# A change to a kernel

A Trainium2 kernel in Tile. Each change is traced through the code before it is run; then its result is given, and at the end why.

## The inputs

From the reference program:

~~~python
D_MODEL = 2048
BATCH = 1
SEQ = 512
DEPTH = 1
MIX_WIDTH = D_MODEL
CONV_WIDTH = D_MODEL // 2
CONV_K = 3
ATTN_WIDTH = MIX_WIDTH - CONV_WIDTH
DIFF_HEAD_DIM = 64
N_DIFF_HEADS = ATTN_WIDTH // (2 * DIFF_HEAD_DIM)
DIFF_V_DIM = 2 * DIFF_HEAD_DIM
Q_BLOCK = 128
ROPE_THETA = 10000.0
NORM_EPS = 1e-6
SUBLN_EPS = 1e-5
N_KEYS = 128
N_EXPERTS = N_KEYS * N_KEYS
PEER_HEADS = 8
PEER_KEY_DIM = 256
PEER_HALF = PEER_KEY_DIM // 2
PEER_TOPK = 16
PEER_BLOCK = 128
N_ADA = 6
IN_COLS = 3 * CONV_WIDTH + 3 * ATTN_WIDTH
kernel_name = "hymba_shortconv_diffattn_peer_adaln"
_drawn_inputs = setup_inputs
def setup_inputs(seed: int = 0) -> dict:
    key = jax.random.key(seed)
    ks = jax.random.split(key, 24)
    f32 = jnp.float32
    nrm = lambda k, shape, std: jax.random.normal(k, shape, f32) * std
    gain = lambda k, shape: 1.0 + 0.02 * jax.random.normal(k, shape, f32)
    L, D = DEPTH, D_MODEL
    return {
        "x": nrm(ks[0], (BATCH, SEQ, D), 1.0),
        "c": nrm(ks[1], (BATCH, D), 1.0),
        "positions": jnp.broadcast_to(jnp.arange(SEQ, dtype=jnp.int32), (BATCH, SEQ)),
        "w_ada": nrm(ks[2], (L, D, N_ADA * D), D ** -0.5),
        "b_ada": nrm(ks[3], (L, N_ADA * D), 0.02),
        "norm1_g": gain(ks[4], (L, D)),
        "w_in": nrm(ks[5], (L, D, IN_COLS), D ** -0.5),
        "conv_w": nrm(ks[6], (L, CONV_K, CONV_WIDTH), CONV_K ** -0.5),
        "q_norm_g": gain(ks[7], (L, DIFF_HEAD_DIM)),
        "k_norm_g": gain(ks[8], (L, DIFF_HEAD_DIM)),
        "lambda_q1": nrm(ks[9], (L, DIFF_HEAD_DIM), 0.1),
        "lambda_k1": nrm(ks[10], (L, DIFF_HEAD_DIM), 0.1),
        "lambda_q2": nrm(ks[11], (L, DIFF_HEAD_DIM), 0.1),
        "lambda_k2": nrm(ks[12], (L, DIFF_HEAD_DIM), 0.1),
        "subln_g": gain(ks[13], (L, DIFF_V_DIM)),
        "w_out": nrm(ks[14], (L, MIX_WIDTH, D), MIX_WIDTH ** -0.5),
        "norm2_g": gain(ks[15], (L, D)),
        "w_peer_q": nrm(ks[16], (L, D, PEER_HEADS * PEER_KEY_DIM), D ** -0.5),
        "sub_keys1": nrm(ks[17], (L, N_KEYS, PEER_HALF), PEER_HALF ** -0.5),
        "sub_keys2": nrm(ks[18], (L, N_KEYS, PEER_HALF), PEER_HALF ** -0.5),
        "expert_u": nrm(ks[19], (L, N_EXPERTS, D), D ** -0.5),
        "expert_v": nrm(ks[20], (L, N_EXPERTS, D), PEER_HEADS ** -0.5),
    }
def setup_inputs(seed=0):
    import zlib
    import numpy as np
    out = dict(_drawn_inputs(seed))
    spreads = {}
    factors = {'q_norm_g': 8.0,
     'k_norm_g': 8.0,
     'lambda_q1': 8.0,
     'lambda_k1': 8.0,
     'lambda_q2': 3.508,
     'lambda_k2': 6.457,
     'subln_g': 6.355,
     'norm2_g': 3.893}
    for name, (base, spread) in spreads.items():
        noise = np.random.default_rng([zlib.crc32(name.encode()), seed]).standard_normal(out[name].shape)
        drawn = base * np.exp(spread * noise) if base else spread * noise
        out[name] = __import__('jax').numpy.asarray(drawn.astype(out[name].dtype))
    for name, factor in factors.items():
        out[name] = (out[name] * factor).astype(out[name].dtype)
    return out
~~~

## The kernel

This version passes the check below. Parts that the changes do not touch are left out, as marked.

~~~python
import math
from contextlib import ExitStack
import numpy as np
import concourse.bass as bass
import concourse.tile as tile
from concourse import mybir
from concourse.masks import make_identity
F32 = mybir.dt.float32
F32R = mybir.dt.float32r
BF16 = mybir.dt.bfloat16
I32 = mybir.dt.int32
U32 = mybir.dt.uint32
AF = mybir.ActivationFunctionType
OP = mybir.AluOpType
AX = mybir.AxisListType
PSUM = bass.MemoryType.PSUM
P = 128
T = 512
D = 2048
KC = D // P
NT = T // P
NH = 8
NEXP = 16384
NK = 128
TOPK = 16
CONV = 1024
NORM_EPS = 1e-6
# ... lines 28 to 36 stand in the diff
def _two_pi_parts():
    rest, parts = 2.0 * math.pi, []
    for _ in range(3):
        e = math.floor(math.log2(rest)) - 7
        c = math.floor(rest / 2.0 ** e) * 2.0 ** e
        parts.append(c)
        rest -= c
    parts.append(float(np.float32(rest)))
# ... lines 45 to 59 stand in the diff
        return bass.AP(tensor=ap.tensor, offset=ap.offset, ap=[[0, P]] + list(ap.ap))
    with ExitStack() as ctx:
# ... lines 62 to 68 stand in the diff
        nc.vector.memset(ones, 1.0)
        eps1 = const.tile([P, 1], F32, name="eps1")
        nc.vector.memset(eps1, NORM_EPS)
        eps2 = const.tile([P, 1], F32, name="eps2")
        nc.vector.memset(eps2, SUBLN_EPS)
        modc = const.tile([P, 6, KC], F32, name="modc")
# ... lines 75 to 77 left out
        a_col = const.tile([P, 2, KC], F32, name="a_col")
        gsub = const.tile([P, 1], F32, name="gsub")
        keysT = const.tile([P, 2, P], F32, name="keysT")
        big_ctx = ctx.enter_context(ExitStack())
        big = big_ctx.enter_context(tc.tile_pool(name="big", bufs=1))
        def big_tile(i):
            return big.tile([P, 2, T], F32R, name=f"big{i}")
        pre = ctx.enter_context(ExitStack())
        psX = pre.enter_context(tc.tile_pool(name="psX", bufs=2, space=PSUM))
        psM = pre.enter_context(tc.tile_pool(name="psM", bufs=4, space=PSUM))
        psS = pre.enter_context(tc.tile_pool(name="psS", bufs=2, space=PSUM))
        gw = pre.enter_context(tc.tile_pool(name="gw", bufs=2))
        wp = pre.enter_context(tc.tile_pool(name="wp", bufs=2))
        def px():
            return psX.tile([P, T], F32, name="px")
        def pm():
            return psM.tile([P, T], F32, name="pm")
        with tc.tile_pool(name="vec", bufs=1) as vec:
# ... lines 96 to 114 left out
            nc.tensor.transpose(t_[:, 0:P], vrow, ident)
            nc.vector.tensor_copy(vcol, t_[:, 0:P])
            nc.vector.tensor_scalar(gsub, ccol[:, 40:41], 1.0 - LAM_INIT, None, op0=OP.mult)
            for i, kk in enumerate((sub_keys1, sub_keys2)):
                kr = vec.tile([P, P], F32, name=f"kr{i}")
                nc.sync.dma_start(kr, kk[0])
# ... lines 121 to 132 stand in the diff
                        nc.vector.tensor_scalar(acc, wt[:, k], s, None, op0=OP.mult)
                    else:
                        nc.vector.scalar_tensor_tensor(acc, wt[:, k], s, acc, op0=OP.mult, op1=OP.add)
            t = px()
            for j in range(4):
                nc.tensor.matmul(t[:, j:j + 1], acc[:, j * P:(j + 1) * P], ones[:, 0:1], start=True, stop=True)
            b0 = sec * KC + cq * 4
            nc.vector.tensor_tensor(out=modc[:, sec, cq * 4:cq * 4 + 4], in0=t[:, 0:4],
                                    in1=vcol[:, b0:b0 + 4], op=OP.add)
        def gain_col(n, sec, cq):
            s = slice(cq * 4, cq * 4 + 4)
# ... lines 144 to 150 stand in the diff
                a = xnp.tile([P, D], F32, name=f"xn{i}")
                nc.sync.dma_start(a, x[i * P:(i + 1) * P, :])
                sq = xt.tile([P, D], F32, name="sq", bufs=1)
                ss = xt.tile([P, 2], F32, name="ss")
# ... lines 155 to 184 stand in the diff
        qt = qkt.enter_context(tc.tile_pool(name="qt", bufs=2))
        qT = qk.tile([P, NH, T], F32, name="qT")
        kT = qk.tile([P, NH, T], F32, name="kT")
        vv = qk.tile([P, NT, CONV], F32, name="vv")
        tab = qk.tile([P, 4, NT, 64], F32, name="tab")
# ... lines 190 to 194 left out
        nc.gpsimd.iota(io, pattern=[[1, P]], base=0, channel_multiplier=-1, allow_small_or_imprecise_dtypes=True)
# ... lines 196 to 226 left out
        for i, l in enumerate((lambda_q1, lambda_q2, lambda_k1, lambda_k2)):
            nc.sync.dma_start(lm[:, i], on_all(l[0]))
        nc.vector.tensor_tensor(out=lm[:, 0:2], in0=lm[:, 0:2], in1=lm[:, 2:4], op=OP.mult)
        le = qt.tile([P, 2], F32, name="le", bufs=1)
        nc.vector.tensor_reduce(le, lm[:, 0:2], axis=AX.X, op=OP.add)
# ... lines 232 to 247 stand in the diff
                continue
            s, hg = divmod(g, 2)
            ss = qt.tile([P, NT, 8], F32, name="qss")
            raws = []
            for i in range(NT):
                r = qt.tile([P, 8, 64], F32, name=f"qraw{i}", bufs=1)
                nc.scalar.activation(r, banks[i].rearrange("p (h d) -> p h d", d=64), AF.Copy)
                sq = qt.tile([P, 8, 64], F32, name="qsq")
# ... lines 256 to 260 left out
            dst = (qT, kT)[s]
            for i in range(NT):
# ... lines 263 to 270 left out
                nc.vector.tensor_tensor(out=r, in0=r, in1=m, op=OP.add)
                t = px()
                rf = r.rearrange("p h d -> p (h d)")
                for h in range(4):
                    nc.tensor.transpose(t[:, h * P:(h + 1) * P], rf[:, h * P:(h + 1) * P], ident)
# ... lines 276 to 284 stand in the diff
            os_ = at.tile([P, 2, NT], F32, name="os_")
            for i in range(NT):
                w = (i + 1) * P
                pr, z = [], at.tile([P, 6], F32, name="z")
                for m in range(2):
                    sp = psS.tile([P, T], F32, name="sp")
# ... lines 291 to 296 left out
                    nc.scalar.activation(p_[:, :w], sp[:, :w], AF.Exp, bias=z[:, m:m + 1],
                                         accum_out=z[:, 2 + m:3 + m])
# ... lines 299 to 313 left out
                sq = at.tile([P, P], F32, name="osq")
                nc.scalar.activation(sq, osb[:, i], AF.Square, accum_out=os_[:, 0, i:i + 1])
            nc.scalar.activation(os_[:, 1], os_[:, 0], AF.Sqrt, bias=eps2, scale=1.0 / P)
            nc.vector.reciprocal(os_[:, 1], os_[:, 1])
            t = px()
            for i in range(NT):
                nc.vector.tensor_scalar(osb[:, i], osb[:, i], os_[:, 1, i:i + 1], None, op0=OP.mult)
# ... lines 321 to 327 stand in the diff
                banks = [pm() for _ in range(2)]
                for kq in range(4):
                    ws = weights(w_in, kq * 512, 4, g * CONV + cp * 256, 256)
                    for k in range(4):
                        kk = kq * 4 + k
                        for n2 in range(2):
                            for n, (a, b) in enumerate(PASSES):
                                nc.tensor.matmul(banks[n2], ws[:, a, k, n2 * P:(n2 + 1) * P], hT[kk][:, b],
                                                 start=(kk == 0 and n == 0), stop=(kk == KC - 1 and n == 2))
                for n2 in range(2):
                    if g == 1:
                        cc = at.tile([P, T], F32, name="cc")
                        nc.scalar.activation(cc, banks[n2], AF.Copy)
                        got.append(cc)
                        continue
                    chn = cp * 2 + n2
                    if g == 2:
                        z = at.tile([P, T + 2], F32, name="cz", bufs=1)
                        nc.vector.memset(z[:, 0:2], 0.0)
                        nc.vector.tensor_tensor(out=z[:, 2:], in0=banks[n2], in1=got[n2], op=OP.mult)
                        y = got[n2]
                        nc.vector.tensor_scalar(y, z[:, 0:T], ccol[:, 16 + chn:17 + chn], None, op0=OP.mult)
                        for j in (1, 2):
                            wc = ccol[:, 16 + j * 8 + chn:17 + j * 8 + chn]
                            nc.vector.scalar_tensor_tensor(y, z[:, j:T + j], wc, y, op0=OP.mult, op1=OP.add)
# ... lines 353 to 391 stand in the diff
                for i in range(NT):
                    nc.tensor.transpose(t[:, i * P:(i + 1) * P], xr[:, i, j * P:(j + 1) * P], ident)
# ... lines 394 to 406 stand in the diff
        rst = x1p.tile([P, T], F32, name="rst")
        nc.scalar.activation(rst, t, AF.Sqrt, bias=eps1, scale=1.0 / D)
# ... lines 409 to 415 stand in the diff
            nc.vector.scalar_tensor_tensor(xs, xs, a_col[:, 1, k:k + 1], rst, op0=OP.mult, op1=OP.mult)
            h2T[k] = big_tile(k)
            sh = modc[:, 3, k:k + 1]
            nc.scalar.activation(h2T[k][:, 0], xs, AF.Identity, bias=sh)
            nc.vector.scalar_tensor_tensor(h2T[k][:, 1], xs, sh, h2T[k][:, 0].bitcast(F32),
# ... lines 421 to 440 stand in the diff
            nc.vector.max_index(out=ix[:, 0:8], in_max=v[:, 0:8], in_values=s)
            nc.vector.max(out=v[:, 8:16], in_=tmp)
            nc.vector.max_index(out=ix[:, 8:16], in_max=v[:, 8:16], in_values=tmp)
        def select(i, hp, s):
            v = tk.tile([P, 2, 2, 16], F32, name="tkv")
# ... lines 446 to 454 left out
            ci = tk.tile([P, 2, NCAND], F32, name="ci")
# ... lines 456 to 464 left out
            for h in range(2):
                hh = hp * 2 + h
                px_ = tk.tile([P, 16], U32, name="tkp")
                pf = tk.tile([P, 16], F32, name="tkpf")
# ... lines 469 to 478 stand in the diff
                ws = weights(w_peer_q, kq * 256, 2, g * 512, 512)
                for k in range(2):
                    kk = kq * 2 + k
                    for j in range(4):
                        for n, (a, b) in enumerate(PASSES):
                            nc.tensor.matmul(banks[j], ws[:, a, k, j * P:(j + 1) * P], h2T[kk][:, b],
                                             start=(kk == 0 and n == 0), stop=(kk == KC - 1 and n == 2))
            qs = []
            for j in range(4):
                q_ = tk.tile([P, T], F32, name=f"pq{j}")
                nc.scalar.activation(q_, banks[j], AF.Copy)
                qs.append(q_)
            for i in range(NT):
                sp = psS.tile([P, T], F32, name="sp")
                for j in range(4):
                    nc.tensor.matmul(sp[:, j * P:(j + 1) * P], qs[j][:, i * P:(i + 1) * P], keysT[:, j % 2],
                                     start=True, stop=True)
# ... lines 496 to 503 stand in the diff
            nc.vector.tensor_copy(mx, gv[:, :, 0])
            nc.vector.tensor_tensor(out=gv, in0=gv, in1=mx[:, :, None].to_broadcast([P, 8, 16]), op=OP.subtract)
            nc.scalar.activation(gv, gv, AF.Exp)
# ... lines 507 to 533 stand in the diff
        psV = ctx.enter_context(tc.tile_pool(name="psV", bufs=4, space=PSUM))
        gp = ctx.enter_context(tc.tile_pool(name="gp", bufs=1))
# ... lines 536 to 631 stand in the diff
                nc.sync.dma_start(ur, expert_u[e * P:(e + 1) * P, hf * 1024:(hf + 1) * 1024])
                for q in range(2):
# ... lines 634 to 651 stand in the diff
                e0 = ch * CH + b2 * 2
                vr = vp.tile([P, 2, 512], F32, name="vr")
                nc.sync.dma_start(vr, expert_v[e0 * P:(e0 + 2) * P, dg * 512:(dg + 1) * 512]
                                  .rearrange("(b p) d -> p b d", p=P))
                vs = vp.tile([P, 2, 2, 512], F32R, name="vs")
                split(vs, vr)
                for bb in range(2):
                    b = b2 * 2 + bb
                    for j in range(4):
                        for n, (a, m) in enumerate(PASSES):
                            nc.tensor.matmul(pv[j][:, :TD], vs[:, a, bb, j * P:(j + 1) * P], W[e0 + bb][:, m],
                                             start=(b == 0 and n == 0), stop=(b == CH - 1 and n == 2))
            for j in range(4):
                k = dg * 4 + j
                if ch == 0:
# ... lines 667 to 710 stand in the diff
_OUTS = [((1, T, D), "float32")]
def kernel(**inputs):
# ... lines 713 to 716 left out
    for name in _INS:
        a = np.ascontiguousarray(inputs[name])
        arrays[f"in_{name}_dram"] = a
        args.append(nc.dram_tensor(f"in_{name}_dram", a.shape, mybir.dt.from_np(a.dtype), kind="ExternalInput").ap())
    for i, (shape, dtype) in enumerate(_OUTS):
        dt = mybir.dt.from_np(np.dtype(dtype))
        args.append(nc.dram_tensor(f"out_{i}_dram", shape, dt, kind="ExternalOutput").ap())
# ... lines 724 to 727 left out
~~~

## The check

Each version is built for the chip and then run in the instruction-level simulator with its race detector on. The run must end, and the outputs must be finite and agree with the reference within bounds. A version can fail by a data race, a semaphore race, a deadlock, NaN or inf, wrong values, a read of memory that it has not written, or a refusal by the build. The simulator fills memory that was never written with NaN and refuses most reads of bytes that still belong to an earlier tile. Tile gives a tile its slot at its first write; tiles of one tag take their slots in the order in which the code first writes them, while other ready work may be reordered; a deadlock over slots is found when the kernel is built. The race detector takes semaphore waits and drains, with what follows from them, as order. Queue order serves between TensorE's matmuls and transposes, except in the row-tile case below; on another engine it does not order a compute instruction's write after an earlier compute instruction's read, whatever the distance. It also counts as data races, when nothing orders them, two engines on one PSUM bank and 32-partition quadrant, reads included; two matmuls from different row tiles of one tiling mode into one bank and quadrant; and two Pool instructions in which different Q7 cores both read or both write the same 16 partitions, the cores being counted from each operand's start partition. A wait on an engine's compute instruction covers its earlier compute instructions. Most reads of SBUF or PSUM bytes last written under another tensor's name are refused, padding included.

## Change 1, to the kernel above

~~~diff
--- before.py
+++ after.py
@@ -28,9 +28,10 @@
 SUBLN_EPS = 1e-5
 THETA = 10000.0
 LAM_INIT = 0.8 - 0.6 * math.exp(0.0)
-TG = 192
+TG = 160
 TD = T - TG
 CH = 8
+GB = 32
 PASSES = ((0, 0), (0, 1), (1, 0))
 CAND = ((0, 2, 16), (2, 4, 8), (4, 8, 4), (8, 16, 1))
 NCAND = 72
@@ -45,15 +46,14 @@
     return parts
 def hymba_peer(tc, x, c, positions, w_ada, b_ada, norm1_g, w_in, conv_w, q_norm_g, k_norm_g,
                lambda_q1, lambda_k1, lambda_q2, lambda_k2, subln_g, w_out, norm2_g,
-               w_peer_q, sub_keys1, sub_keys2, expert_u, expert_v, out, dbg=None):
+               w_peer_q, sub_keys1, sub_keys2, expert_u, expert_v, out):
     nc = tc.nc
-    dbg = dbg or {}
     x, out = x[0], out[0]
     w_ada, w_in, w_out, w_peer_q = w_ada[0], w_in[0], w_out[0], w_peer_q[0]
     expert_u, expert_v = expert_u[0], expert_v[0]
-    def split(dst, src):
+    def split(dst, src, eng=None):
         nc.scalar.activation(dst[:, 0], src, AF.Copy)
-        nc.vector.tensor_tensor(out=dst[:, 1], in0=src, in1=dst[:, 0].bitcast(F32), op=OP.subtract)
+        (eng or nc.vector).tensor_tensor(out=dst[:, 1], in0=src, in1=dst[:, 0].bitcast(F32), op=OP.subtract)
     def rows(ap, n):
         return ap.rearrange("(r c) -> r c", r=n)
     def on_all(ap):
@@ -62,7 +62,9 @@
         const = ctx.enter_context(tc.tile_pool(name="const", bufs=1))
         y_dram = tc.dram_tile([KC, P, T], F32, name="y_dram")
         x1_dram = tc.dram_tile([KC, P, T], F32, name="x1_dram")
-        g_dram = tc.dram_tile([NK, NK, TD], F32, name="g_dram")
+        g_dram = tc.dram_tile([TD // GB, NK, NK, GB], F32, name="g_dram")
+        h_dram = tc.dram_tile([P, D], F32, name="h_dram")
+        a_dram = tc.dram_tile([P, D], F32, name="a_dram")
         ident = const.tile([P, P], F32, name="ident")
         make_identity(nc, ident)
         ones = const.tile([P, P], F32, name="ones")
@@ -121,12 +123,12 @@
                 t_ = px()
                 nc.tensor.transpose(t_[:, 0:P], kr, ident)
                 nc.vector.tensor_copy(keysT[:, i, :], t_[:, 0:P])
-        def ada(sec, cq, eng):
+        def ada(sec, cq):
             acc = gw.tile([P, 512], F32, name="ada_acc")
             c0 = sec * D + cq * 512
             for kq in range(8):
                 wt = gw.tile([P, 2, 512], F32, name="ada_w", bufs=3)
-                eng.dma_start(wt, w_ada[kq * 256:(kq + 1) * 256, c0:c0 + 512].rearrange("(k p) n -> p k n", p=P))
+                nc.sync.dma_start(wt, w_ada[kq * 256:(kq + 1) * 256, c0:c0 + 512].rearrange("(k p) n -> p k n", p=P))
                 for k in range(2):
                     s = scol[:, kq * 2 + k:kq * 2 + k + 1]
                     if kq == 0 and k == 0:
@@ -144,7 +146,22 @@
             nc.vector.scalar_tensor_tensor(a_col[:, n, s], modc[:, sec, s], 1.0,
                                            vcol[:, 96 + n * KC + cq * 4:96 + n * KC + cq * 4 + 4],
                                            op0=OP.add, op1=OP.mult)
+        def weights(w, r0, nk, c0, n):
+            raw = wp.tile([P, nk, n], F32, name="wraw", bufs=4)
+            nc.sync.dma_start(raw, w[r0:r0 + nk * P, c0:c0 + n].rearrange("(k p) n -> p k n", p=P))
+            ws = wp.tile([P, 2, nk, n], F32R, name="wsp", bufs=3)
+            split(ws, raw, nc.gpsimd)
+            return ws
         hT = [None] * KC
+        def qkv_mm(banks, g, kq):
+            ws = weights(w_in, kq * 256, 2, 3 * CONV + g * 512, 512)
+            for k in range(2):
+                kk = kq * 2 + k
+                for i in range(NT):
+                    for n, (a, b) in enumerate(PASSES):
+                        nc.tensor.matmul(banks[i], hT[kk][:, a, i * P:(i + 1) * P], ws[:, b, k],
+                                         start=(kk == 0 and n == 0), stop=(kk == KC - 1 and n == 2))
+        banks0 = [pm() for _ in range(NT)]
         with tc.tile_pool(name="xn", bufs=1) as xnp, tc.tile_pool(name="xt", bufs=2) as xt:
             xn = []
             for i in range(NT):
@@ -155,30 +172,22 @@
                 nc.scalar.activation(sq, a, AF.Square, accum_out=ss[:, 0:1])
                 nc.scalar.activation(ss[:, 1:2], ss[:, 0:1], AF.Sqrt, bias=eps1, scale=1.0 / D)
                 nc.vector.reciprocal(ss[:, 1:2], ss[:, 1:2])
-                nc.vector.tensor_scalar(a, a, ss[:, 1:2], None, op0=OP.mult)
+                nc.scalar.activation(a, a, AF.Copy, scale=ss[:, 1:2])
                 xn.append(a)
             for cq in range(4):
-                ada(0, cq, nc.sync)
-                ada(1, cq, nc.sync)
+                ada(0, cq)
+                ada(1, cq)
                 gain_col(0, 1, cq)
                 for k in range(cq * 4, cq * 4 + 4):
                     t = px()
                     for i in range(NT):
                         nc.tensor.transpose(t[:, i * P:(i + 1) * P], xn[i][:, k * P:(k + 1) * P], ident)
                     h = xt.tile([P, T], F32, name="h")
-                    nc.vector.tensor_scalar(h, t, a_col[:, 0, k:k + 1], modc[:, 0, k:k + 1],
-                                            op0=OP.mult, op1=OP.add)
+                    nc.scalar.activation(h, t, AF.Identity, scale=a_col[:, 0, k:k + 1], bias=modc[:, 0, k:k + 1])
                     hT[k] = big_tile(k)
-                    split(hT[k], h)
-        if "hT" in dbg:
-            for k in range(KC):
-                nc.sync.dma_start(dbg["hT"][k], hT[k].bitcast(F32))
-        def weights(w, r0, nk, c0, n, name="w"):
-            raw = wp.tile([P, nk, n], F32, name="wraw", bufs=4)
-            nc.sync.dma_start(raw, w[r0:r0 + nk * P, c0:c0 + n].rearrange("(k p) n -> p k n", p=P))
-            ws = wp.tile([P, 2, nk, n], F32R, name="wsp", bufs=3)
-            split(ws, raw)
-            return ws
+                    split(hT[k], h, nc.gpsimd)
+                qkv_mm(banks0, 0, 2 * cq)
+                qkv_mm(banks0, 0, 2 * cq + 1)
         att = pre.enter_context(ExitStack())
         qk = att.enter_context(tc.tile_pool(name="qk", bufs=1))
         qkt = att.enter_context(ExitStack())
@@ -232,16 +241,22 @@
         nc.scalar.activation(le, le, AF.Exp)
         nc.vector.tensor_tensor(out=nlam, in0=le[:, 1:2], in1=le[:, 0:1], op=OP.subtract)
         nc.vector.tensor_scalar(nlam, nlam, -LAM_INIT, None, op0=OP.add)
+        later = [(sec, cq) for sec in (2, 3, 4, 5) for cq in range(4)]
+        def ada_later(n):
+            for _ in range(n):
+                if later:
+                    sec, cq = later.pop(0)
+                    ada(sec, cq)
+                    if sec == 4:
+                        gain_col(1, 4, cq)
         for g in range(6):
-            banks = [pm() for _ in range(NT)]
-            for kq in range(8):
-                ws = weights(w_in, kq * 256, 2, 3 * CONV + g * 512, 512)
-                for k in range(2):
-                    kk = kq * 2 + k
-                    for i in range(NT):
-                        for n, (a, b) in enumerate(PASSES):
-                            nc.tensor.matmul(banks[i], hT[kk][:, a, i * P:(i + 1) * P], ws[:, b, k],
-                                             start=(kk == 0 and n == 0), stop=(kk == KC - 1 and n == 2))
+            if g == 0:
+                banks = banks0
+            else:
+                banks = [pm() for _ in range(NT)]
+                for kq in range(8):
+                    qkv_mm(banks, g, kq)
+                ada_later(2)
             if g >= 4:
                 for i in range(NT):
                     nc.scalar.activation(vv[:, i, (g - 4) * 512:(g - 3) * 512], banks[i], AF.Copy)
@@ -276,9 +291,6 @@
                 nc.scalar.activation(dst[:, hg * 4:hg * 4 + 4, i * P:(i + 1) * P],
                                      t.rearrange("p (h t) -> p h t", t=P), AF.Copy)
         qkt.close()
-        if "qT" in dbg:
-            nc.sync.dma_start(dbg["qT"], qT)
-            nc.sync.dma_start(dbg["kT"], kT)
         at = att.enter_context(tc.tile_pool(name="at", bufs=2))
         def head(h):
             osb = at.tile([P, NT, P], F32, name="osb")
@@ -321,7 +333,7 @@
                 nc.tensor.transpose(t[:, i * P:(i + 1) * P], osb[:, i], ident)
             yt = at.tile([P, T], F32, name="yt", bufs=1)
             nc.scalar.activation(yt, t, AF.Copy, scale=gsub)
-            nc.gpsimd.dma_start(y_dram[8 + h], yt)
+            nc.sync.dma_start(y_dram[8 + h], yt)
         def conv(cp):
             got = []
             for g in (1, 2, 0):
@@ -353,39 +365,38 @@
                     else:
                         y = got[n2]
                         nc.vector.tensor_tensor(out=y, in0=banks[n2], in1=y, op=OP.mult)
-                        nc.gpsimd.dma_start(y_dram[chn], y)
+                        nc.sync.dma_start(y_dram[chn], y)
         for cp in range(4):
-            conv(cp)
-            ada(2, cp, nc.gpsimd)
             head(2 * cp)
             head(2 * cp + 1)
+            conv(cp)
+            ada_later(2)
         att.close()
         wo = pre.enter_context(ExitStack())
         x1p = wo.enter_context(tc.tile_pool(name="x1p", bufs=1))
         xw = wo.enter_context(tc.tile_pool(name="xw", bufs=2))
         yT = [None] * KC
-        for k in range(KC):
+        order = list(range(6)) + list(range(8, KC)) + [6, 7]
+        for k in order:
             yr = xw.tile([P, T], F32, name="yr")
             nc.sync.dma_start(yr, y_dram[k])
             yT[k] = big_tile(k)
-            split(yT[k], yr)
+            split(yT[k], yr, nc.gpsimd)
         x1 = []
         sqs = x1p.tile([P, T], F32, name="sqs")
         for dg in range(4):
             xr = xw.tile([P, NT, 512], F32, name="xr")
-            nc.gpsimd.dma_start(xr, x[:, dg * 512:(dg + 1) * 512].rearrange("(i p) d -> p i d", p=P))
+            nc.sync.dma_start(xr, x[:, dg * 512:(dg + 1) * 512].rearrange("(i p) d -> p i d", p=P))
             banks = [pm() for _ in range(4)]
             for kq in range(8):
-                ws = weights(w_out, kq * 256, 2, dg * 512, 512)
+                kk0 = order[2 * kq]
+                ws = weights(w_out, kk0 * P, 2, dg * 512, 512)
                 for k in range(2):
-                    kk = kq * 2 + k
                     for j in range(4):
                         for n, (a, b) in enumerate(PASSES):
-                            nc.tensor.matmul(banks[j], ws[:, a, k, j * P:(j + 1) * P], yT[kk][:, b],
-                                             start=(kk == 0 and n == 0), stop=(kk == KC - 1 and n == 2))
-            ada(3, dg, nc.gpsimd)
-            ada(4, dg, nc.gpsimd)
-            gain_col(1, 4, dg)
+                            nc.tensor.matmul(banks[j], ws[:, a, k, j * P:(j + 1) * P], yT[kk0 + k][:, b],
+                                             start=(kq == 0 and k == 0 and n == 0),
+                                             stop=(kq == 7 and k == 1 and n == 2))
             for j in range(4):
                 k = dg * 4 + j
                 t = px()
@@ -394,13 +405,13 @@
                 xs = x1p.tile([P, T], F32, name=f"x1_{k}")
                 nc.scalar.activation(xs, t, AF.Copy)
                 nc.vector.scalar_tensor_tensor(xs, banks[j], modc[:, 2, k:k + 1], xs, op0=OP.mult, op1=OP.add)
-                nc.gpsimd.dma_start(x1_dram[k], xs)
+                nc.sync.dma_start(x1_dram[k], xs)
                 if k == 0:
                     nc.scalar.activation(sqs, xs, AF.Square)
                 else:
                     sq = xw.tile([P, T], F32, name="xsq")
                     nc.scalar.activation(sq, xs, AF.Square)
-                    nc.vector.tensor_tensor(out=sqs, in0=sqs, in1=sq, op=OP.add)
+                    nc.gpsimd.tensor_tensor(out=sqs, in0=sqs, in1=sq, op=OP.add)
                 x1.append(xs)
         t = px()
         nc.tensor.matmul(t, ones, sqs, start=True, stop=True)
@@ -409,7 +420,9 @@
         nc.vector.reciprocal(rst, rst)
         ga = ctx.enter_context(tc.tile_pool(name="ga", bufs=1, side="right"))
         NG = 2 if TG > P else 1
-        h2n = [ga.tile([P, D], F32, name=f"h2n{g}") for g in range(NG)]
+        nb = TG - P
+        fold = P // nb if nb else 0
+        h2n = ga.tile([P, D], F32, name="h2n")
         h2T = [None] * KC
         for k in range(KC):
             xs = x1[k]
@@ -421,20 +434,30 @@
                                            op0=OP.add, op1=OP.subtract)
             hg = xw.tile([P, 2 * P], F32, name="hg")
             nc.scalar.activation(hg[:, :TG], xs[:, :TG], AF.Identity, bias=sh)
-            if NG == 2:
-                nc.scalar.activation(hg[:, TG:], xs[:, P:TG], AF.Identity, bias=sh)
+            for f in range(1, fold):
+                nc.gpsimd.tensor_copy(hg[:, P + f * nb:P + (f + 1) * nb], hg[:, P:TG])
             t = px()
             for g in range(NG):
                 nc.tensor.transpose(t[:, g * P:(g + 1) * P], hg[:, g * P:(g + 1) * P], ident)
-            for g in range(NG):
-                nc.scalar.activation(h2n[g][:, k * P:(k + 1) * P], t[:, g * P:(g + 1) * P], AF.Copy)
+            nc.scalar.activation(h2n[:, k * P:(k + 1) * P], t[:, 0:P], AF.Copy)
+            if NG == 2:
+                hb = xw.tile([P, P], F32, name="hb")
+                nc.scalar.activation(hb, t[:, P:2 * P], AF.Copy)
+                nc.sync.dma_start(h_dram[:, k * P:(k + 1) * P], hb)
         wo.close()
+        res = ctx.enter_context(tc.tile_pool(name="res", bufs=1, side="right"))
+        hd_p = ctx.enter_context(tc.tile_pool(name="hd_p", bufs=1, side="right"))
         tk = pre.enter_context(tc.tile_pool(name="tk", bufs=2))
-        res = ctx.enter_context(tc.tile_pool(name="res", bufs=1, side="right"))
         iot = tk.tile([P, NCAND], F32, name="iot", bufs=1)
         nc.gpsimd.iota(iot, pattern=[[1, NCAND]], base=0, channel_multiplier=0, allow_small_or_imprecise_dtypes=True)
-        idxf = [res.tile([P, P], F32, name=f"idxf{i}") for i in range(NT)]
-        gate = [res.tile([P, P], F32, name=f"gate{i}") for i in range(NT)]
+        idxf = [tk.tile([P, P], F32, name=f"idxf{i}", bufs=1) for i in range(NT)]
+        gate = [(res if i == 0 else tk).tile([P, P], F32, name=f"gate{i}", bufs=1) for i in range(NT)]
+        hd = []
+        def dense_tokens(k):
+            t = hd_p.tile([P, 2, TD], F32R, name=f"hd{k}")
+            for a in range(2):
+                nc.scalar.activation(t[:, a], h2T[k][:, a, TG:].bitcast(F32), AF.Copy)
+            hd.append(t)
         def top16(v, ix, s, tmp):
             nc.vector.max(out=v[:, 0:8], in_=s)
             nc.vector.match_replace(out=tmp, in_to_replace=v[:, 0:8], in_values=s, imm_value=-3.0e38)
@@ -469,10 +492,11 @@
                 tmp = tk.tile([P, NCAND], F32, name="tkt2")
                 top16(gate[i][:, hh * 16:hh * 16 + 16], px_, cv[:, h], tmp)
                 nc.vector.tensor_copy(pf, px_)
-                for k in range(16):
-                    junk = tk.tile([P, NCAND], F32, name="tkj")
-                    nc.vector.scalar_tensor_tensor(junk, iot, pf[:, k:k + 1], ci[:, h], op0=OP.is_equal,
-                                                   op1=OP.mult, accum_out=idxf[i][:, hh * 16 + k:hh * 16 + k + 1])
+                eq = tk.tile([P, 16, NCAND], F32, name="tkj")
+                nc.vector.tensor_tensor(out=eq, in0=iot[:, None, :].to_broadcast([P, 16, NCAND]),
+                                        in1=pf[:, :, None].to_broadcast([P, 16, NCAND]), op=OP.is_equal)
+                nc.gpsimd.tensor_tensor(out=eq, in0=eq, in1=ci[:, h, None, :].to_broadcast([P, 16, NCAND]), op=OP.mult)
+                nc.vector.tensor_reduce(idxf[i][:, hh * 16:hh * 16 + 16], eq, axis=AX.X, op=OP.add)
         for g in range(4):
             banks = [pm() for _ in range(4)]
             for kq in range(8):
@@ -496,8 +520,14 @@
                 s = tk.tile([P, 2, 2, P], F32, name="tks")
                 nc.scalar.activation(s, sp.rearrange("p (h m n) -> p h m n", h=2, m=2), AF.Copy)
                 select(i, g, s)
-            ada(5, g, nc.gpsimd)
-        idxu, i1f, i2f = [None] * NT, [None] * NT, [None] * NT
+            for k in range(4 * g, 4 * g + 4):
+                dense_tokens(k)
+        idxu = [None] * NT
+        opT = [None] * NT
+        if NG == 2:
+            w = P // fold
+            ib = res.tile([P, w], U32, name="ib")
+            gb_ = res.tile([P, w], F32, name="gb_")
         for i in range(NT):
             gv = gate[i].rearrange("p (h k) -> p h k", k=16)
             mx = tk.tile([P, 8], F32, name="gmx")
@@ -507,27 +537,25 @@
             nc.vector.tensor_reduce(mx, gv, axis=AX.X, op=OP.add)
             nc.vector.reciprocal(mx, mx)
             nc.vector.tensor_tensor(out=gv, in0=gv, in1=mx[:, :, None].to_broadcast([P, 8, 16]), op=OP.mult)
-            idxu[i] = res.tile([P, P], U32, name=f"idxu{i}")
+            idxu[i] = (res if i == 0 else tk).tile([P, P], U32, name=f"idxu{i}", bufs=1)
             nc.vector.tensor_copy(idxu[i], idxf[i])
-            if "idx" in dbg:
-                nc.sync.dma_start(dbg["idx"][i], idxf[i])
-                nc.sync.dma_start(dbg["g"][i], gate[i])
-        if "x1" in dbg:
-            nc.sync.dma_start(dbg["x1"], x1_dram)
-            nc.sync.dma_start(dbg["y"], y_dram)
-            nc.sync.dma_start(dbg["modc"], modc)
-        if dbg.get("stop"):
-            pre.close()
-            return
+            if i == 1 and NG == 2:
+                for f in range(fold):
+                    nc.sync.dma_start(ib[f * nb:(f + 1) * nb, :], idxu[1][0:nb, f * w:(f + 1) * w])
+                    nc.sync.dma_start(gb_[f * nb:(f + 1) * nb, :], gate[1][0:nb, f * w:(f + 1) * w])
+            if (i + 1) * P > TG:
+                iu = tk.tile([P, 2, P], U32, name="iu")
+                fi = tk.tile([P, 2, P], F32, name="fi")
+                nc.vector.tensor_scalar(iu[:, 0], idxu[i], 7, None, op0=OP.logical_shift_right)
+                nc.vector.tensor_scalar(iu[:, 1], idxu[i], NK - 1, None, op0=OP.bitwise_and)
+                nc.vector.tensor_copy(fi, iu)
+                t = px()
+                nc.tensor.transpose(t[:, 0:P], fi[:, 0], ident)
+                nc.tensor.transpose(t[:, P:2 * P], fi[:, 1], ident)
+                nc.tensor.transpose(t[:, 2 * P:3 * P], gate[i], ident)
+                opT[i] = res.tile([P, 3, P], F32, name=f"opT{i}")
+                nc.scalar.activation(opT[i], t[:, 0:3 * P].rearrange("p (a t) -> p a t", t=P), AF.Copy)
         pre.close()
-        res2 = ctx.enter_context(tc.tile_pool(name="res2", bufs=1, side="right"))
-        hd_p = ctx.enter_context(tc.tile_pool(name="hd_p", bufs=1, side="right"))
-        hd = []
-        for k in range(KC):
-            t = hd_p.tile([P, 2, TD], F32R, name=f"hd{k}")
-            nc.scalar.activation(t[:, 0], h2T[k][:, 0, TG:].bitcast(F32), AF.Copy)
-            nc.vector.tensor_copy(t[:, 1], h2T[k][:, 1, TG:].bitcast(F32))
-            hd.append(t)
         big_ctx.close()
         psT = ctx.enter_context(tc.tile_pool(name="psT", bufs=2, space=PSUM))
         psA = ctx.enter_context(tc.tile_pool(name="psA", bufs=2, space=PSUM))
@@ -536,96 +564,48 @@
         wpool = ctx.enter_context(tc.tile_pool(name="wpool", bufs=CH + 2))
         up_ctx = ctx.enter_context(ExitStack())
         up = up_ctx.enter_context(tc.tile_pool(name="up", bufs=2))
-        slots = [(0, j) for j in range(P)]
         gidx, ggate = [idxu[0]], [gate[0]]
         if NG == 2:
-            nb = TG - P
-            fold = P // nb
-            w = P // fold
-            ib = gp.tile([P, w], U32, name="ib")
-            gb_ = gp.tile([P, w], F32, name="gb_")
-            for f in range(fold):
-                nc.sync.dma_start(ib[f * nb:(f + 1) * nb, :], idxu[1][0:nb, f * w:(f + 1) * w])
-                nc.sync.dma_start(gb_[f * nb:(f + 1) * nb, :], gate[1][0:nb, f * w:(f + 1) * w])
             gidx.append(ib)
             ggate.append(gb_)
-            slots += [(1, j) for j in range(w)]
-        ga_a = gp.tile([P, 2, P], F32, name="ga_a")
-        gacc = [gp.tile([P, D], F32, name=f"gacc{g}") for g in range(NG)]
-        def gather_u(n):
-            g, j = slots[n]
+        ga_a = gp.tile([P, P], F32, name="ga_a")
+        gacc = gp.tile([P, D], F32, name="gacc")
+        def gathered(src, g, j):
             t = gp.tile([P, D], F32, name="gt", bufs=2)
-            nc.gpsimd.indirect_dma_start(out=t, out_offset=None, in_=expert_u,
+            nc.gpsimd.indirect_dma_start(out=t, out_offset=None, in_=src,
                                          in_offset=bass.IndirectOffsetOnAxis(ap=gidx[g][:, j:j + 1], axis=0))
-            nc.vector.scalar_tensor_tensor(t, t, 1.0, h2n[g], op0=OP.mult, op1=OP.mult,
-                                           accum_out=ga_a[:, g, j:j + 1])
-        def gather_w():
-            for g in range(NG):
-                w = gidx[g].shape[1]
-                nc.scalar.activation(ga_a[:, g, :w], ga_a[:, g, :w], AF.Gelu)
-                nc.vector.tensor_tensor(out=ga_a[:, g, :w], in0=ga_a[:, g, :w], in1=ggate[g], op=OP.mult)
-        def gather_v(n):
-            g, j = slots[n]
-            t = gp.tile([P, D], F32, name="gt", bufs=2)
-            nc.gpsimd.indirect_dma_start(out=t, out_offset=None, in_=expert_v,
-                                         in_offset=bass.IndirectOffsetOnAxis(ap=gidx[g][:, j:j + 1], axis=0))
-            s = ga_a[:, g, j:j + 1]
+            return t
+        def gather_u(g, j):
+            t = gathered(expert_u, g, j)
+            nc.vector.scalar_tensor_tensor(t, t, 1.0, h2n, op0=OP.mult, op1=OP.mult, accum_out=ga_a[:, j:j + 1])
+        def gather_w(g, w):
+            nc.scalar.activation(ga_a[:, :w], ga_a[:, :w], AF.Gelu)
+            nc.vector.tensor_tensor(out=ga_a[:, :w], in0=ga_a[:, :w], in1=ggate[g], op=OP.mult)
+        def gather_v(g, j):
+            t = gathered(expert_v, g, j)
+            s = ga_a[:, j:j + 1]
             if j == 0:
-                nc.vector.tensor_scalar(gacc[g], t, s, None, op0=OP.mult)
+                nc.vector.tensor_scalar(gacc, t, s, None, op0=OP.mult)
             else:
-                nc.vector.scalar_tensor_tensor(gacc[g], t, s, gacc[g], op0=OP.mult, op1=OP.add)
-        steps = [(gather_u, n) for n in range(len(slots))] + [(gather_w, None)] + \
-                [(gather_v, n) for n in range(len(slots))]
+                nc.vector.scalar_tensor_tensor(gacc, t, s, gacc, op0=OP.mult, op1=OP.add)
+        def gather_next():
+            nc.sync.dma_start(a_dram, gacc)
+            nc.sync.dma_start(h2n, h_dram)
+        steps = []
+        for g in range(NG):
+            w = P if g == 0 else P // fold
+            if g:
+                steps.append((gather_next, ()))
+            steps += [(gather_u, (g, j)) for j in range(w)] + [(gather_w, (g, w))] + \
+                     [(gather_v, (g, j)) for j in range(w)]
         done = [0]
         def gather_to(frac):
-            upto = min(len(steps), math.ceil(len(steps) * frac))
-            while done[0] < upto:
-                f, n = steps[done[0]]
-                f() if n is None else f(n)
+            while done[0] < min(len(steps), math.ceil(len(steps) * frac)):
+                f, a = steps[done[0]]
+                f(*a)
                 done[0] += 1
-        NBLK = 64
-        with tc.tile_pool(name="gs", bufs=1) as gs:
-            iof = gs.tile([P, P], F32, name="iof")
-            nc.gpsimd.iota(iof, pattern=[[1, P]], base=0, channel_multiplier=0, allow_small_or_imprecise_dtypes=True)
-            opT = [None] * NT
-            for i in range(NT):
-                if (i + 1) * P <= TG:
-                    continue
-                iu = gs.tile([P, P], U32, name="iu", bufs=2)
-                fi = gs.tile([P, 2, P], F32, name="fi", bufs=2)
-                nc.vector.tensor_scalar(iu, idxu[i], 7, None, op0=OP.logical_shift_right)
-                nc.vector.tensor_copy(fi[:, 0], iu)
-                iu = gs.tile([P, P], U32, name="iu", bufs=2)
-                nc.vector.tensor_scalar(iu, idxu[i], NK - 1, None, op0=OP.bitwise_and)
-                nc.vector.tensor_copy(fi[:, 1], iu)
-                t = psT.tile([P, 4, P], F32, name="pt")
-                nc.tensor.transpose(t[:, 0], fi[:, 0], ident)
-                nc.tensor.transpose(t[:, 1], fi[:, 1], ident)
-                nc.tensor.transpose(t[:, 2], gate[i], ident)
-                o = gs.tile([P, 3, P], F32, name=f"opT{i}")
-                nc.scalar.activation(o, t[:, 0:3], AF.Copy)
-                opT[i] = o
-            for t0 in range(TG, T, NBLK):
-                gt_ = gs.tile([P, NK, NBLK], F32, name="gtile")
-                for t4 in range(0, NBLK, 4):
-                    pg = psV.tile([P, 4, P], F32, name="pv")
-                    for j in range(4):
-                        i, tt = divmod(t0 + t4 + j, P)
-                        o = opT[i]
-                        oh2 = gs.tile([P, P], F32, name="oh2", bufs=4)
-                        oh1 = gs.tile([P, P], F32, name="oh1", bufs=4)
-                        nc.vector.tensor_scalar(oh2, iof, o[:, 1, tt:tt + 1], None, op0=OP.is_equal)
-                        nc.vector.tensor_scalar(oh1, iof, o[:, 0, tt:tt + 1], o[:, 2, tt:tt + 1],
-                                                op0=OP.is_equal, op1=OP.mult)
-                        nc.tensor.matmul(pg[:, j], oh2, oh1, start=True, stop=True)
-                    nc.scalar.activation(gt_[:, :, t4:t4 + 4], pg.rearrange("p t n -> p n t"), AF.Copy)
-                nc.sync.dma_start(g_dram[:, :, t0 - TG:t0 - TG + NBLK], gt_)
-        vp = ctx.enter_context(tc.tile_pool(name="vp", bufs=2, side="right"))
-        acc = vp.tile([P, KC, TD], F32, name="acc", bufs=1)
-        W = {}
+        W, GE, G4 = {}, {}, {}
         def u_block(e):
-            g = up.tile([P, TD], F32, name="g", bufs=3)
-            nc.sync.dma_start(g, g_dram[:, e, :])
             pa = psA.tile([P, T], F32, name="pa")
             for hf in range(2):
                 ur = up.tile([P, 1024], F32, name="ur")
@@ -634,18 +614,46 @@
                     pt = psT.tile([P, 4, P], F32, name="pt")
                     for j in range(4):
                         nc.tensor.transpose(pt[:, j], ur[:, (q * 4 + j) * P:(q * 4 + j + 1) * P], ident)
-                    ut = up.tile([P, 2, 4, P], F32R, name="ut", bufs=5)
+                    ut = up.tile([P, 2, 4, P], F32R, name="ut", bufs=4)
                     split(ut, pt)
                     for j in range(4):
                         k = hf * 8 + q * 4 + j
                         for n, (a, b) in enumerate(PASSES):
                             nc.tensor.matmul(pa[:, :TD], ut[:, a, j], hd[k][:, b],
                                              start=(k == 0 and n == 0), stop=(k == KC - 1 and n == 2))
-            ge = up.tile([P, TD], F32, name="ge")
-            nc.scalar.activation(ge, pa[:, :TD], AF.Gelu)
-            nc.vector.tensor_tensor(out=ge, in0=ge, in1=g, op=OP.mult)
+            GE[e] = up.tile([P, TD // GB, GB], F32, name="ge", bufs=CH)
+            nc.scalar.activation(GE[e].rearrange("p b t -> p (b t)"), pa[:, :TD], AF.Gelu)
+        def w_block(e):
+            if e % 4 == 0:
+                G4[0] = up.tile([P, TD // GB, 4, GB], F32, name="g4")
+                nc.sync.dma_start(G4[0], g_dram[:, :, e:e + 4, :].rearrange("b p i t -> p b i t"))
+            ge = GE.pop(e)
+            nc.vector.tensor_tensor(out=ge, in0=ge, in1=G4[0][:, :, e % 4, :], op=OP.mult)
             W[e] = wpool.tile([P, 2, TD], F32R, name="W")
-            split(W[e], ge)
+            split(W[e], ge.rearrange("p b t -> p (b t)"))
+        with tc.tile_pool(name="gs", bufs=2) as gs:
+            iof = gs.tile([P, P], F32, name="iof", bufs=1)
+            nc.gpsimd.iota(iof, pattern=[[1, P]], base=0, channel_multiplier=0, allow_small_or_imprecise_dtypes=True)
+            for b in range(TD // GB):
+                gt_ = gs.tile([P, NK, GB], F32, name="gtile")
+                for t4 in range(0, GB, 4):
+                    i, tt = divmod(TG + b * GB + t4, P)
+                    o = opT[i]
+                    oh = gs.tile([P, 2, 4, P], F32, name="oh")
+                    nc.vector.tensor_tensor(out=oh, in0=iof[:, None, None, :].to_broadcast([P, 2, 4, P]),
+                                            in1=o[:, 0:2, tt:tt + 4, None].to_broadcast([P, 2, 4, P]), op=OP.is_equal)
+                    og = gs.tile([P, 4, P], F32, name="og")
+                    nc.gpsimd.tensor_tensor(out=og, in0=oh[:, 0], in1=o[:, 2, tt:tt + 4, None].to_broadcast([P, 4, P]),
+                                            op=OP.mult)
+                    pg = psV.tile([P, 4, P], F32, name="pv")
+                    for j in range(4):
+                        nc.tensor.matmul(pg[:, j], oh[:, 1, j], og[:, j], start=True, stop=True)
+                    nc.scalar.activation(gt_[:, :, t4:t4 + 4], pg.rearrange("p t n -> p n t"), AF.Copy)
+                nc.sync.dma_start(g_dram[b], gt_)
+                if b < CH:
+                    u_block(b)
+        vp = ctx.enter_context(tc.tile_pool(name="vp", bufs=2, side="right"))
+        acc = vp.tile([P, KC, TD], F32, name="acc", bufs=1)
         def v_group(ch, dg):
             pv = [psV.tile([P, T], F32, name="pv") for _ in range(4)]
             for b2 in range(CH // 2):
@@ -667,44 +675,52 @@
                     nc.vector.tensor_copy(acc[:, k], pv[j][:, :TD])
                 else:
                     nc.vector.tensor_tensor(out=acc[:, k], in0=acc[:, k], in1=pv[j][:, :TD], op=OP.add)
-        NB = NK
-        nch = NB // CH
+        nch = NK // CH
+        fin = None
         for ch in range(nch):
             for b in range(CH):
-                u_block(ch * CH + b)
-                gather_to((ch * CH + b + 1) / NB)
+                e = ch * CH + b
+                if ch:
+                    u_block(e)
+                w_block(e)
+                gather_to((e + 1) / NK)
             if ch == nch - 1:
                 up_ctx.close()
                 fin = ctx.enter_context(tc.tile_pool(name="fin", bufs=2))
             for dg in range(4):
                 v_group(ch, dg)
-                if ch == nch - 1:
-                    xs = fin.tile([P, 4, T], F32, name="xs", bufs=1)
-                    nc.sync.dma_start(xs, x1_dram[dg * 4:(dg + 1) * 4].rearrange("k p t -> p k t"))
+                if ch < nch - 1:
+                    continue
+                xs = fin.tile([P, 4, T], F32, name="xs", bufs=1)
+                nc.sync.dma_start(xs, x1_dram[dg * 4:(dg + 1) * 4].rearrange("k p t -> p k t"))
+                if NG == 2:
+                    ar = fin.tile([P, 512], F32, name="ar")
+                    nc.sync.dma_start(ar, a_dram[:, dg * 512:(dg + 1) * 512])
+                else:
+                    ar = gacc[:, dg * 512:(dg + 1) * 512]
+                for j in range(4):
+                    k = dg * 4 + j
+                    pt = psT.tile([P, 4, P], F32, name="pt")
+                    nc.tensor.transpose(pt[:, 0], ar[:, j * P:(j + 1) * P], ident)
+                    ft = fin.tile([P, TG], F32, name="ft")
+                    nc.scalar.activation(ft[:, 0:P], pt[:, 0], AF.Copy)
+                    if NG == 2:
+                        nc.tensor.transpose(pt[:, 1], gacc[:, k * P:(k + 1) * P], ident)
+                        nc.scalar.activation(ft[:, P:], pt[:, 1, 0:nb], AF.Copy)
+                        for f in range(1, fold):
+                            nc.vector.tensor_tensor(out=ft[:, P:], in0=ft[:, P:],
+                                                    in1=pt[:, 1, f * nb:(f + 1) * nb], op=OP.add)
+                    g2 = modc[:, 5, k:k + 1]
+                    nc.vector.scalar_tensor_tensor(xs[:, j, 0:TG], ft, g2, xs[:, j, 0:TG], op0=OP.mult, op1=OP.add)
+                    nc.vector.scalar_tensor_tensor(xs[:, j, TG:], acc[:, k], g2, xs[:, j, TG:],
+                                                   op0=OP.mult, op1=OP.add)
+                for i in range(NT):
+                    po = psV.tile([P, T], F32, name="pv")
                     for j in range(4):
-                        k = dg * 4 + j
-                        pt = psT.tile([P, 4, P], F32, name="pt")
-                        for g in range(NG):
-                            nc.tensor.transpose(pt[:, g], gacc[g][:, k * P:(k + 1) * P], ident)
-                        ft = fin.tile([P, TG], F32, name="ft")
-                        nc.scalar.activation(ft[:, 0:P], pt[:, 0], AF.Copy)
-                        if NG == 2:
-                            nc.scalar.activation(ft[:, P:], pt[:, 1, 0:nb], AF.Copy)
-                            for f in range(1, fold):
-                                nc.vector.tensor_tensor(out=ft[:, P:], in0=ft[:, P:],
-                                                        in1=pt[:, 1, f * nb:(f + 1) * nb], op=OP.add)
-                        g2 = modc[:, 5, k:k + 1]
-                        nc.vector.scalar_tensor_tensor(xs[:, j, 0:TG], ft, g2, xs[:, j, 0:TG],
-                                                       op0=OP.mult, op1=OP.add)
-                        nc.vector.scalar_tensor_tensor(xs[:, j, TG:], acc[:, k], g2, xs[:, j, TG:],
-                                                       op0=OP.mult, op1=OP.add)
-                    for i in range(NT):
-                        po = psV.tile([P, T], F32, name="pv")
-                        for j in range(4):
-                            nc.tensor.transpose(po[:, j * P:(j + 1) * P], xs[:, j, i * P:(i + 1) * P], ident)
-                        ot = fin.tile([P, T], F32, name="ot")
-                        nc.scalar.activation(ot, po, AF.Copy)
-                        nc.sync.dma_start(out[i * P:(i + 1) * P, dg * 512:(dg + 1) * 512], ot)
+                        nc.tensor.transpose(po[:, j * P:(j + 1) * P], xs[:, j, i * P:(i + 1) * P], ident)
+                    ot = fin.tile([P, T], F32, name="ot")
+                    nc.scalar.activation(ot, po, AF.Copy)
+                    nc.sync.dma_start(out[i * P:(i + 1) * P, dg * 512:(dg + 1) * 512], ot)
 _INS = ["x", "c", "positions", "w_ada", "b_ada", "norm1_g", "w_in", "conv_w", "q_norm_g", "k_norm_g",
         "lambda_q1", "lambda_k1", "lambda_q2", "lambda_k2", "subln_g", "w_out", "norm2_g",
         "w_peer_q", "sub_keys1", "sub_keys2", "expert_u", "expert_v"]
~~~

### Trace

1. The hunks, in order.
- Constants: TG 192 to 160, so TD = 352; new GB = 32.
- `dbg` is removed; `split` takes an engine; `g_dram` becomes [11,128,128,32]; `h_dram` and `a_dram` are added.
- `ada` always loads on sync. `weights` moves up and subtracts on Pool. `qkv_mm` and `banks0` appear, and group 0 runs inside the norm loop. Some VectorE scaling becomes ScalarE.
- `ada_later` pops sections 2 to 5. Head runs before conv. The y loads follow `order`.
- One `h2n`, with folded `hg` and `hb` to `h_dram`.
- `res` and `hd_p` open before `tk`; `dense_tokens` runs in the peer loop. `tkj` becomes [P,16,72]. `ib`, `gb_` and `opT` are made before `pre.close()`.
- Gather runs group after group with one `gacc`. `u_block` splits off `w_block`; `gs` is rebuilt; the final block reads `a_dram`.

2. Do the new constants divide? nb = 160 - 128 = 32, fold = 4, w = 32, and 352 / 32 = 11. For b = 0, `divmod(160, 128)` gives i = 1, tt = 32. For b = 10, t4 = 28 it is 508, so i = 3, tt = 124. A group of four never crosses a multiple of 128. `opT` exists for i = 1, 2, 3, since `(i + 1) * P > TG` excludes only 0. The indices close.

3. Is group 0 complete? `qkv_mm(banks0, 0, 2 * cq)` takes kk = 4cq, 4cq+1 and the next call 4cq+2, 4cq+3. At cq = 0 kk starts at 0 with start; at cq = 3 it ends at 15 with stop. Each bank holds one group over its full 512 columns. In between, printed code uses only `px`. psX 2 + psM 4 + psS 2 is 8 banks. This closes.

4. Pool operands: `split(ws, raw, nc.gpsimd)`, `split(hT[k], h, nc.gpsimd)`, `split(yT[k], yr, nc.gpsimd)`, the `sqs` add, the `hg` copies, the `eq` and `og` products are all SBUF. The PSUM source in `split(ut, pt)` keeps VectorE. The `hg` copies go from 128:160 to 160:192, 192:224, 224:256, disjoint and all written by the preceding activation or the copy itself before the transpose. Legal.

5. Are modulation columns ready? `later` holds 16 entries; groups 1 to 5 call `ada_later(2)`, ten pops, and four conv trips offer eight. All 16 finish before the w_out stage; section 4 is followed by `gain_col`. `order[2 * kq]` gives 0, 2, 4, 8, 10, 12, 14, 6, each followed by its odd neighbour, so w_out rows and `yT[kk0 + k]` match. Closed.

6. Space in the peer stage: what is open together? `wo.close()` has run, while `pre`, with `gw` and `wp`, and `big` stay open until after the routing. Bytes per partition:
- `big`: 16 × 2 × 512 × 4 = 65536.
- `wp`: `wraw` 4 × 4096 = 16384, `wsp` 3 × 8192 = 24576, so 40960.
- `gw`: `ada_acc` 2 × 2048, `ada_w` 3 × 4096, so 16384.
- `ga`: `h2n` 8192.
- `hd_p`: 16 × 2 × 352 × 4 = 45056.
- `res`: `idxu0` and `gate0` 1024, `ib` and `gb_` 256, `opT` 3 × 1536, so 5888.
Subtotal 182016.

7. `tk` on top, two buffers unless stated: `pq0` to `pq3` 4 × 2 × 2048 = 16384; `tkj` 2 × 4608 = 9216; `tks` 4096; `idxf` four at 512, `gate` three, `idxu` three, 5120; `iu` and `fi` 4096; `ci` 1152; `tkt2` 576; `tkv` 512; `iot` 288. That is 41440. The subtotal becomes 223456, and the larger printed `const` tiles (`ident`, `ones`, `modc`, `a_col`, `keysT`) add 2560, giving 226016 before the other tiles.

8. What is the limit? The Trainium skill's SBUF page gives 224 KiB active, about 208 KiB = 212992 usable after the descriptor scratch. 226016 is about 13 KB over. Could some of it be closed already? `big_ctx.close()` stands after `pre.close()`, and `h2T` is read by the w_peer_q matmuls and `dense_tokens`; `gw` and `wp` belong to `pre`. `hd_p` is now entered before `tk`, whereas the old code entered it after `pre.close()`. Without `hd_p` the stage would be near 181000, so the move of `hd_p` is what overruns.

9. As a calibration, the last stage: `ga` 8192, `res` 5888, `hd` 45056, `gp` 16384 + 512 + 8192, `up` 8192 + 16384 + 11264 + 11264, `wpool` 28160, `vp` 8192 + 16384 + 22528 = 206592, with step 7's 2560 for `const` 209152. That is about 3,700 short of the roughly 212,800 usable, before the other `const` tiles. The `gs` stage has 159488 + 45568 (two `gtile` 32768, `oh` 8192, `og` 4096, `iof` 512) = 205056. Both fit; only the peer stage does not.

10. The gate product: `oh` carries dim 0 = high bits, dim 1 = low; `og` scales the high ones. The matmul gives [low, high], so `gt_` is [i2, i1, t], and `g_dram[:, :, e:e + 4, :]` selects i1 = e. `GE` has 8 slots; blocks 0 to 7 fill them, and `w_block` frees each before block 8. No slot cycle.

11. Gather: rows f·32 + r of `ib` hold slots f·32.. of token 128 + r, matching the folded `h_dram`. `gather_next` saves `gacc` in `a_dram` before group 1 overwrites it; Tile orders these accesses. The end sums four 32-column pieces. Values look right.

12. Weighing: data flow, slots and operand placement close. What stands out is the peer stage, which asks for more SBUF than the usable 208 KiB on every schedule, so a build refusal for lack of space is expected first. The doubt left is whether pool regions are all held at once, as the nested contexts indicate.

Verdict before the run: the build refuses it (chance of passing: 30 in 100).

### Result

The version was refused by the build.

~~~text
ValueError: Not enough space for pool "tk" with 43.90625 kb per partition, max_allocated=0 in MemoryType.SB. There was 26.75 kb per partition left
  Pool allocated at kernel.py:450
  line 741, in kernel: hymba_peer(tc, *args)
  line 61, in hymba_peer: with ExitStack() as ctx:
~~~

## Trying a fix

Step 8 found this overrun: "tk" asks 43.90625 KiB where 26.75 remain, 17568 bytes short, once `hd_p` opens early. A repair must supply those bytes. `gw` is idle after `att.close()` (16384); one `tkj` buffer adds 4608, so `dense_tokens` stays in the peer loop.

~~~diff
--- before.py
+++ after.py
@@ -89,6 +89,7 @@
         psM = pre.enter_context(tc.tile_pool(name="psM", bufs=4, space=PSUM))
         psS = pre.enter_context(tc.tile_pool(name="psS", bufs=2, space=PSUM))
-        gw = pre.enter_context(tc.tile_pool(name="gw", bufs=2))
         wp = pre.enter_context(tc.tile_pool(name="wp", bufs=2))
+        gw_ctx = pre.enter_context(ExitStack())
+        gw = gw_ctx.enter_context(tc.tile_pool(name="gw", bufs=2))
         def px():
             return psX.tile([P, T], F32, name="px")
@@ -373,4 +374,5 @@
             ada_later(2)
         att.close()
+        gw_ctx.close()
         wo = pre.enter_context(ExitStack())
         x1p = wo.enter_context(tc.tile_pool(name="x1p", bufs=1))
@@ -493,5 +495,5 @@
                 top16(gate[i][:, hh * 16:hh * 16 + 16], px_, cv[:, h], tmp)
                 nc.vector.tensor_copy(pf, px_)
-                eq = tk.tile([P, 16, NCAND], F32, name="tkj")
+                eq = tk.tile([P, 16, NCAND], F32, name="tkj", bufs=1)
                 nc.vector.tensor_tensor(out=eq, in0=iot[:, None, :].to_broadcast([P, 16, NCAND]),
                                         in1=pf[:, :, None].to_broadcast([P, 16, NCAND]), op=OP.is_equal)
~~~

With `gw` above `wp` and closed before `wo` opens, pools still close in stack order. 16384 + 4608 = 20992 bytes cover the 17568 missing, with 3424 to spare. All sixteen `later` entries are popped before that close. One `tkj` slot only makes the next write wait for the reduction. The tightest later stage, step 9, needs about 210200 of 212992 bytes by the message's totals. A second fault, hidden until now by the early refusal, is the main doubt. Chance of passing: 80 in 100.

The patched version passed the check.

The patched version passed, so the pools fit and no second fault showed; it was not run on a chip. The patch cures the fault, with `dense_tokens` still in the peer loop. It gives up the overlap of one `tkj` product with the previous one's reduction. The run does not test the two parts alone; by the sums `gw` alone falls 1184 bytes short. `pq0` to `pq3` with `bufs=1` would free 8192 instead of `tkj`.

## Why change 1 failed

A pool is placed only if its full size per partition is free beside every pool still open; the refusal names the size that `tk` asks for and what was left. Before the change one order protected these lines: `pre.close()` ran before `hd_p` was entered. The growth of `tkj` from 576 bytes to 9216 adds to the shortfall but does not make it: with the old size `tk` would still be 8928 bytes short, and without `hd_p` the pool fits with the new size.

On a chip. The build refuses this version, so no program exists and nothing reaches a chip.

The trace in hindsight. Steps 6 to 8 decided it, by the right cause: `hd_p`, `gw` and `wp` are all held when `tk` is placed.

Step 7 is false in "That is 41440": the message gives 44960 bytes. The listed terms do sum to 41440, but the printed `tkp`, `tkpf` and `gmx` (320 bytes) were dropped, and the other 3200 are unprinted or rounding. Step 8's "about 13 KB over" is also low, by these 3520 bytes and by the 1024 by which `const` and the unprinted rest exceed 2560.

The doubt in step 12, whether nested pools are held at once, is settled: the 27392 bytes left match the sum of the open pools under the 208 KiB limit, to within those 1024 bytes. The patched version shows that the later stages summed in step 9 fit.

To carry over. When a change enters a large pool earlier, as `hd_p` is here, or enlarges a tag, add up in bytes every pool still open at that point, `const` included, and check which idle pools have not been closed.
